# A change to a kernel

A Trainium2 kernel in Tile for eight cores. Each change is traced through the code before it is run; then its result is given, and at the end why.

## The inputs

From the reference program:

~~~python
D_MODEL = 1024
BATCH = 1
SEQ = 512
DEPTH = 1
ATTN_GROUPS = ((128, 1), (512, 4), (2048, 16))
N_ATTN_GROUPS = len(ATTN_GROUPS)
HEADS_PER_GROUP = 6
ATTN_HEADS = N_ATTN_GROUPS * HEADS_PER_GROUP
HEAD_DIM = 64
ATTN_WIDTH = ATTN_HEADS * HEAD_DIM
ATTN_OUT_WIDTH = HEADS_PER_GROUP * HEAD_DIM
REL_BUCKETS = 32
REL_MAX_DISTANCE = 2048
POOL_WINDOWS = (2, 4, 8, 16)
POOL_WIDTH = D_MODEL
POOL_GROUP = POOL_WIDTH // len(POOL_WINDOWS)
SSD_INNER = D_MODEL
SSD_HEAD_DIM = 64
SSD_HEADS = SSD_INNER // SSD_HEAD_DIM
SSD_GROUPS = 2
SSD_STATE = 128
SSD_CONV = 4
SSD_CHUNK = 128
SSD_XBC = SSD_INNER + 2 * SSD_GROUPS * SSD_STATE
D_FF = 2816
FFN_CONV = 3
N_BRANCH = 3
NORM_EPS = 1e-6
IN_SPLIT_SIZES = (ATTN_WIDTH, ATTN_WIDTH, ATTN_WIDTH, POOL_WIDTH, SSD_INNER, SSD_XBC, SSD_HEADS, N_BRANCH * D_MODEL)
IN_WIDTH = sum(IN_SPLIT_SIZES)
kernel_name = "hybrid_gated_dilattn_pool_ssd_trunk"
~~~

The reference program's inputs, by name, type and shape, before any split over the cores:

~~~text
x: bfloat16 [1, 512, 1024]
rel_bias: bfloat16 [32, 18]
ln1_g: bfloat16 [1, 1024]
w_in: bfloat16 [1, 1024, 10128]
b_gate: bfloat16 [1, 3072]
w_a: bfloat16 [1, 384, 1024]
pool_w: bfloat16 [1, 4, 256, 256]
pool_scale: bfloat16 [1, 1024]
w_b: bfloat16 [1, 1024, 1024]
ssd_conv_w: bfloat16 [1, 4, 1536]
ssd_conv_b: bfloat16 [1, 1536]
ssd_dt_bias: bfloat16 [1, 16]
ssd_a_log: bfloat16 [1, 16]
ssd_d: bfloat16 [1, 16]
ssd_norm_w: bfloat16 [1, 1024]
w_c: bfloat16 [1, 1024, 1024]
w_o: bfloat16 [1, 1024, 1024]
ln2_g: bfloat16 [1, 1024]
ffn_w_up: bfloat16 [1, 1024, 5632]
ffn_conv_w: bfloat16 [1, 3, 5632]
ffn_conv_b: bfloat16 [1, 5632]
ffn_w_down: bfloat16 [1, 2816, 1024]
final_g: bfloat16 [1024]
~~~

## The kernel

This version passes the check below. Parts that the changes do not touch are left out, as marked.

~~~python
import math
from contextlib import ExitStack
import numpy as np
import ml_dtypes
import concourse.bass as bass
from concourse import mybir
BF = mybir.dt.bfloat16
F32 = mybir.dt.float32
ALU = mybir.AluOpType
ACT = mybir.ActivationFunctionType
AX = mybir.AxisListType
GROUPS = [list(range(8))]
EPS = 1e-6
NEG = -1.0e30
BUCKETS = 32
MAXDIST = 2048
KT = 8
TOK = 512
OWN = 64
def input_shard_spec():
    eight = ("core_a", "core_b", "hbm")
    return {
        "b_gate": (None, eight),
        "ssd_dt_bias": (None, eight),
        "ssd_a_log": (None, eight),
        "ssd_d": (None, eight),
        "ffn_w_down": (None, eight, None),
    }
def _bucket(dist):
    half = BUCKETS // 2
    nf = np.maximum(dist, 1).astype(np.float32)
    large = half + (np.log(nf / np.float32(half)) / np.float32(math.log(MAXDIST / half))
                    * np.float32(BUCKETS - half)).astype(np.int32)
    return np.where(dist < half, dist, np.minimum(large, BUCKETS - 1))
# ... lines 35 to 37 left out
    for res in range(4):
# ... lines 39 to 48 left out
def _pool_bands():
    out = np.zeros((4, 128, 272), np.float32)
    k = np.arange(128)[:, None]
    t = np.arange(128)[None, :]
    for gi, w in enumerate((2, 4, 8, 16)):
        inside = ((t - k) >= 0) & ((t - k) < w)
        out[gi, :, 0:128] = inside / np.minimum(t + 1, w) - (t == k)
        out[gi, :, 128:256] = inside / w - (t == k)
        far = t[:, :16] + 128 - k
        out[gi, :, 256:272] = ((far >= 0) & (far < w)) / w
    return out.astype(ml_dtypes.bfloat16)
def kernel(tc, ins, outs):
    nc = tc.nc
    pid = nc.partition_id()
    hh = pid // 4
    res = pid % 4
    ds = bass.ds
    def mm(out, lhsT, rhs, start=True, stop=True):
        nc.tensor.matmul(out, lhsT, rhs, start=start, stop=stop)
# ... lines 68 to 70 left out
    scr = nc.dram_tensor("bias_rows", [6 * 1536], BF)
    ET = mybir.EngineType
    with ExitStack() as outer:
        outer.enter_context(tc.manual_schedule(engines={ET.PE, ET.Activation, ET.SP}))
        sb = outer.enter_context(tc.sbuf_pool(name="sb", bufs=1))
        psp = outer.enter_context(tc.psum_pool(name="ps", bufs=8))
        ctx = ExitStack()
        cur = [sb]
        def T(shape, dt, name):
            return cur[0].tile(shape, dt, name=name)
        def PS(shape=(128, 512), dt=F32, name="ps"):
            return psp.tile(list(shape), dt, name=name, tag="ps")
        pw = T([128, 4, 2, 256], BF, "pw")
        wb = T([128, KT, 1024], BF, "wb")
        wc = T([128, KT, 1024], BF, "wc")
        wa = T([96, 4, 1024], BF, "wa")
        wo = T([128, KT, 1024], BF, "wo")
        snd_p = T([128, 8, OWN], BF, "snd_p")
        snd_s = T([128, 8, OWN], BF, "snd_s")
        snd_a = T([96, 2, 8, 16], BF, "snd_a")
        snd_g = T([128, 8, 3, OWN], BF, "snd_g")
        ident = T([128, 128], BF, "ident")
        ones = T([128, 128], BF, "ones")
        mhalf = T([128, 4], F32, "mhalf")
        epsc = T([128, 1], F32, "epsc")
        pv = T([128, 64], F32, "pv")
        frow = T([8, 352], BF, "frow")
        xown = T([64, 1024], BF, "xown")
        rp = T([128, 8, OWN], BF, "rp")
        rs = T([128, 8, OWN], BF, "rs")
        ra = T([96, 8, 2, 16], BF, "ra")
        rg = T([128, 8, 3, OWN], BF, "rg")
        warm = T([128, 4], F32, "warm")
        p1 = ctx.enter_context(tc.sbuf_pool(name="p1", bufs=1))
        cur[0] = p1
        def table(func):
            nc.scalar.activation(warm[:, 1:2], warm[:, 0:1], func)
        def exchange(dst, src, pattern):
            with tc.collective(replica_groups=GROUPS, shared_outs=[dst[:]], sems=1) as cc:
                inc = cc.remote_dma_broadcast_einops(dst[:], src[:], remote_sem=cc.sems[0], rearrange=pattern)
                cc.wait_inc(cc.sems[0], inc, acquire=[dst[:]])
        def share(dst, src, pattern):
            with tc.collective(replica_groups=GROUPS, shared_outs=[d for d in dst], sems=len(dst)) as cc:
                incs = [cc.remote_dma_broadcast_einops(d, o, remote_sem=cc.sems[n], repeat=pattern)
                        for n, (d, o) in enumerate(zip(dst, src))]
                for n, d in enumerate(dst):
                    cc.wait_inc(cc.sems[n], incs[n], acquire=[d])
        SYNC = mybir.DependencyInfo(mybir.DependencyClass.Sync, mybir.DependencyReason.DATA)
        paced = []
        def load(out, in_, depth=2):
            d = nc.sync.dma_start(out=out, in_=in_)
            if len(paced) >= depth:
                tc.add_manual_dep(d.ins, paced[-depth].ins.name, SYNC, reason="paced loads")
            paced.append(d)
            return d
        xin = T([128, 4, 1024], BF, "xin")
        rows1 = T([8, 128], BF, "rows1")
        tab = T([33, 18], BF, "tab")
        nc.scalar.dma_start(out=rows1[:], in_=ins["ln1_g"][0].rearrange("(k p) -> k p", p=128))
        for t in range(4):
            nc.sync.dma_start(out=xin[:, t, :], in_=ins["x"][0, t * 128:(t + 1) * 128, :])
        W = ins["w_in"][0].rearrange("(k p) c -> p k c", p=128)
        wtri = T([128, KT, 384], BF, "wtri")
# ... lines 134 to 139 left out
        frows = PTall[0:6].rearrange("p a b c -> p (a b c)")[:, 0:1536].rearrange("p (m b) -> p m b", b=6)
# ... lines 141 to 152 left out
        load(pw[:], ins["pool_w"][0].rearrange("g (k p) d -> p g k d", p=128))
        for dst, name in ((wb, "w_b"), (wc, "w_c")):
            src = ins[name][0].rearrange("(k p) d -> p k d", p=128)
            for k in range(0, KT, 2):
                load(dst[:, k:k + 2, :], src[:, k:k + 2, :])
        A = ins["w_a"][0]
        load(wa[:, 0:2, :], A[0:192, :].rearrange("(q p) d -> p q d", p=96))
        load(wa[:, 2, :], A[256:352, :])
        load(wa[0:32, 3, :], A[352:384, :], 3)
        load(wa[32:96, 3, :], A[192:256, :], 4)
        anti8 = T([128, 128], BF, "anti8")
        tri = T([128, 128], BF, "tri")
        tgt = T([128, 128], BF, "tgt")
        negm = T([128, 4, 128], BF, "negm")
        nc.vector.memset(warm[:], 1.0)
        nc.vector.memset(epsc[:], EPS)
        nc.vector.memset(ident[:], 0.0)
        nc.vector.memset(anti8[:], 0.0)
        nc.vector.memset(tri[:], 1.0)
        nc.vector.memset(tgt[:], 1.0)
        nc.vector.memset(negm[:], 0.0)
        nc.vector.memset(ones[:], 1.0)
        nc.vector.memset(mhalf[:], -0.5)
        nc.vector.memset(tab[32:33, :], NEG)
        table(ACT.Sqrt)
        nc.gpsimd.affine_select(out=ident[:], in_=ident[:], compare_op=ALU.not_equal, fill=1.0, base=0,
                                pattern=[[-1, 128]], channel_multiplier=1)
        rows = T([16, 128], BF, "rows")
        rows2 = T([35, 128], BF, "rows2")
        head2 = T([128, 3, 2], BF, "head2")
        bands = T([128, 272], BF, "bands")
        nc.gpsimd.dma_start(out=rows[0:4, :], in_=ins["ssd_conv_w"][0][:, ds(pid * 128, 128)])
        nc.gpsimd.dma_start(out=rows[4:8, :], in_=ins["ssd_conv_w"][0][:, ds(hh * 128 + 1024, 128)])
        nc.gpsimd.dma_start(out=rows[8:12, :], in_=ins["ssd_conv_w"][0][:, ds(hh * 128 + 1280, 128)])
        nc.gpsimd.dma_start(out=rows[12:13, :], in_=ins["ssd_conv_b"][:, ds(pid * 128, 128)])
        nc.gpsimd.dma_start(out=rows[13:14, :], in_=ins["ssd_conv_b"][:, ds(hh * 128 + 1024, 128)])
        nc.gpsimd.dma_start(out=rows[14:15, :], in_=ins["ssd_conv_b"][:, ds(hh * 128 + 1280, 128)])
        nc.gpsimd.dma_start(out=head2[:, 0, :], in_=ins["ssd_dt_bias"][0].partition_broadcast(128))
        nc.gpsimd.dma_start(out=bands[:], in_=bands_d[ds(pid // 2, 1), :, :].rearrange("o p c -> (o p) c"))
        nc.gpsimd.affine_select(out=tgt[:], in_=tgt[:], compare_op=ALU.is_gt, fill=0.0, base=0,
# ... lines 193 to 205 left out
        M = T([128, 2, 512], BF, "M")
# ... lines 207 to 217 left out
        with tc.manual_schedule(engines={ET.DVE}):
            def square(t):
                if t % 2 == 0:
                    nc.vector.scalar_tensor_tensor(sgs_all[:].rearrange("p a b -> p (a b)"), xin[:, t, :], 1.0, xin[:, t, :],
                                                   op0=ALU.mult, op1=ALU.mult, accum_out=ss[:, t:t + 1])
                else:
                    nc.scalar.activation(M[:].rearrange("p a b -> p (a b)"), xin[:, t, :], ACT.Square, accum_out=ss[:, t:t + 1])
            def root(t):
                nc.scalar.activation(rstd[:, t:t + 1], ss[:, t:t + 1], ACT.Sqrt, bias=epsc[:], scale=1.0 / 1024)
                nc.vector.reciprocal(rstd[:, t:t + 1], rstd[:, t:t + 1])
                nc.vector.tensor_scalar(dgs[t][:], ident[:], rstd[:, t:t + 1], None, op0=ALU.mult)
            def flip(t):
                for half in range(2):
                    up = PS(name="ups")
                    for k in range(4):
                        kk = half * 4 + k
                        mm(up[:, k * 128:(k + 1) * 128], xin[:, t, kk * 128:(kk + 1) * 128], dgs[t][:])
                    dst = uT[:, half * 4:half * 4 + 4, t * 128:(t + 1) * 128]
                    if half == 0 or t == 3:
                        nc.vector.tensor_tensor(dst, up[:].rearrange("p (k j) -> p k j", k=4),
                                                G1[:, 4 * half:4 * half + 4].unsqueeze(2).to_broadcast([128, 4, 128]), op=ALU.mult)
                    else:
                        for k in range(4):
                            nc.scalar.activation(dst[:, k], up[:, k * 128:(k + 1) * 128], ACT.Copy, scale=G1[:, 4 + k:5 + k])
            square(0)
            root(0)
            square(1)
            root(1)
            square(2)
            square(3)
            root(2)
            root(3)
            for t in range(4):
                flip(t)
        pin = T([128, 4, 128], BF, "pin")
        dtr = T([128, 4, 2], F32, "dtr")
        for t in range(4):
            pp = PS()
            for k in range(KT):
                mm(pp[:, 0:130], uT[:, k, t * 128:(t + 1) * 128], wpd[:, k, :], start=k == 0, stop=k == KT - 1)
            nc.vector.tensor_copy(pin[:, t, :], pp[:, 0:128])
            nc.vector.tensor_tensor(dtr[:, t, :], pp[:, 128:130], head2[:, 0, :], op=ALU.add)
        dt = T([128, 4, 2], F32, "dt")
        nc.scalar.activation(dt[:], dtr[:], ACT.Softplus)
        uTr = T([128, KT, 128], BF, "uTr")
        uv = uT.rearrange("p k (j r) -> p k j r", r=4)
        pv_ps = PS([128, 1024], BF)
        nc.tensor.transpose(pv_ps[:, 0:15], rows[0:15, :], ident[0:15, 0:15])
        nc.vector.tensor_copy(pv[:, 0:15], pv_ps[:, 0:15])
        cdiag = T([128, 12, 128], BF, "cdiag")
        for i in range(12):
            nc.vector.tensor_scalar(cdiag[:, i, :], ident[:], pv[:, i:i + 1], None, op0=ALU.mult)
        for c in range(3):
            bp = PS()
            if c < 2:
                mm(bp[0:6, :], tab[:, 0:6], onehot[:, c * 512:c * 512 + 512])
            else:
                for g in (1, 2):
                    mm(bp[0:6, (g - 1) * 256:g * 256], tab[:, 6 * g:6 * g + 6], onehot[:, (3 + g) * 256:(4 + g) * 256])
            put = nc.scalar.copy if c == 0 else nc.vector.tensor_copy
            put(frows[:, :, 2 * c:2 * c + 2].rearrange("p m b -> p b m"), bp[0:6, :].rearrange("p (b m) -> p b m", b=2))
        nc.scalar.dma_start(out=scr[:].rearrange("(a b) -> a b", b=1536), in_=frows.rearrange("p m b -> p (m b)"))
        for n, name in enumerate(("pool_scale", "ssd_norm_w", "ln2_g", "final_g")):
            src = ins[name] if name == "final_g" else ins[name][0]
            nc.gpsimd.dma_start(out=rows2[n * 8:n * 8 + 8, :], in_=src.rearrange("(k p) -> k p", p=128))
        for s in range(2):
            nc.gpsimd.dma_start(out=frow[s * 4:s * 4 + 3, :], in_=ins["ffn_conv_w"][0][:, ds(pid * 352 + s * 2816, 352)])
            nc.gpsimd.dma_start(out=frow[s * 4 + 3:s * 4 + 4, :], in_=ins["ffn_conv_b"][:, ds(pid * 352 + s * 2816, 352)])
        nc.gpsimd.dma_start(out=xown[:], in_=ins["x"][0, ds(pid * 64, 64), :])
        snd_q = T([128, 2, 4, 2, 128], BF, "snd_q")
        rq = T([128, 8, 2, 128], BF, "rq")
        ebs, Ls = [], []
        def decay(h):
            bc = PS()
            for c in range(4):
                mm(bc[:, c * 128:(c + 1) * 128], abf[:, c, h:h + 1].to_broadcast([128, 128]), tri[:])
            sg = PS()
            mm(sg[:], ident[:], negm[:].rearrange("p c l -> p (c l)"), start=True, stop=False)
            for c in range(4):
                mm(sg[:, c * 128:(c + 1) * 128], abf[:, c, h:h + 1].to_broadcast([128, 128]), tri[:], start=False, stop=c == 3)
            eb = T([128, 512], BF, f"eb{h}")
            nc.scalar.activation(eb[:], bc[:], ACT.Exp)
            sgs = sgs_all[:, h, :].rearrange("p (c l) -> p c l", c=4)
            nc.vector.tensor_tensor(sgs, sg[:].rearrange("p (c l) -> p c l", c=4),
                                    acs[:, :, h].unsqueeze(2).to_broadcast([128, 4, 128]), op=ALU.subtract)
            L = T([128, 512], BF, f"L{h}")
            nc.scalar.activation(L[:], sgs_all[:, h, :], ACT.Exp)
            ebs.append(eb)
            Ls.append(L)
        def tri_proj(b, dsts):
            qp = PS()
            for k in range(KT):
                mm(qp[:], wtri[:, k, b * 128:(b + 1) * 128], uT[:, k, :], start=k == 0, stop=k == KT - 1)
            for n, (h, at) in enumerate(dsts):
                put = nc.scalar.copy if (b + n) % 2 else nc.vector.tensor_copy
                put(snd_q[:, h, :, at, :], qp[:].rearrange("p (j r) -> p r j", r=4))
        tri_proj(0, ((0, 0),))
        d32 = T([128, 1], F32, "d32")
        nc.vector.tensor_copy(d32[:], head2[:, 2, 0:1])
        A2 = T([128, 2], F32, "A2")
        nc.scalar.activation(A2[:], head2[:, 1, :], ACT.Exp)
        nc.vector.tensor_scalar(A2[:], A2[:], -1.0, None, op0=ALU.mult)
        abf = T([128, 4, 2], BF, "abf")
        nc.vector.tensor_tensor(abf[:], dt[:], A2[:].unsqueeze(1).to_broadcast([128, 4, 2]), op=ALU.mult)
        aflat = abf[:].rearrange("p c h -> p (c h)")
        tri_proj(1, ((0, 1), (1, 1)))
        tp = PS()
        mm(tp[:, 0:8], tgt[:], aflat)
        mm(tp[:, 8:16], ones[:], aflat)
        mm(tp[:, 16:24], tri[:], aflat)
        dec = T([128, 2, 4, 2], F32, "dec")
        nc.scalar.activation(dec[:].rearrange("p a c h -> p (a c h)"), tp[:, 0:16], ACT.Exp)
        acs = T([128, 4, 2], F32, "acs")
        nc.vector.tensor_copy(acs[:].rearrange("p c h -> p (c h)"), tp[:, 16:24])
        decay(0)
        tri_proj(2, ((1, 0),))
        decay(1)
        exchange(rq, snd_q[:].rearrange("p h r b j -> p (h r) b j"), "R p S b j -> S p R b j")
        table(ACT.Silu)
        nc.scalar.copy(uTr[:].unsqueeze(3), uv[:, :, :, ds(res, 1)])
        pre = T([128, 515], BF, "pre")
        preg = T([128, 2, 131], BF, "preg")
        bcs = T([128, 2, 128], BF, "bcs")
        bca = T([128, 8, 2, 128], BF, "bca")
        BC = T([128, 2, 512], BF, "BC")
        xs = T([128, 512], BF, "xs")
        zs = T([128, 512], BF, "zs")
        nc.vector.memset(pre[:, 0:3], 0.0)
        bcp = PS()
        for b in range(2):
            for k in range(KT):
                mm(bcp[:, b * 131:(b + 1) * 131], wssd[:, k, 128 + b * 128:256 + b * 128], uTp[:, k, ds(res * 128, 131)],
                   start=k == 0, stop=k == KT - 1)
        nc.vector.tensor_copy(preg[:].rearrange("p b j -> p (b j)"), bcp[:, 0:262])
# ... lines 352 to 354 left out
        nc.vector.tensor_copy(pre[:, 3:515], sp[:])
        gp = PS()
        for b in range(2):
            for j in range(4):
                mm(gp[:, b * 128:(b + 1) * 128], cdiag[:, 4 + b * 4 + j, :], preg[:, b, j:j + 128], start=j == 0, stop=j == 3)
            nc.scalar.activation(bcs[:, b, :], gp[:, b * 128:(b + 1) * 128], ACT.Silu, bias=pv[:, 13 + b:14 + b])
        share([bca[:]], [bcs[:]], "R p b j -> S p R b j")
        nc.vector.tensor_copy(BC[:].rearrange("p b (r j) -> p r b j", r=4), bca[:, ds(hh * 4, 4)])
        dps = PS()
        for m in range(4):
            mm(dps[:, m * 128:(m + 1) * 128], pin[:, m, :], bands[:, 0:128] if m == 0 else bands[:, 128:256],
               start=True, stop=m == 0)
            if m:
                mm(dps[:, m * 128:m * 128 + 16], pin[:, m - 1, :], bands[:, 256:272], start=False, stop=True)
        nc.vector.tensor_copy(snd_p[:].rearrange("p a b -> p (a b)"), dps[:])
        cp = PS()
        for j in range(4):
            mm(cp[:], cdiag[:, j, :], pre[:, j:j + 512], start=j == 0, stop=j == 3)
        nc.scalar.activation(xs[:], cp[:], ACT.Silu, bias=pv[:, 12:13])
        V2 = T([128, 192], BF, "V2")
        vt = T([128, 2, 192], BF, "vt")
        vp = PS()
        for k in range(KT):
            mm(vp[:, 0:192], uTr[:, k, :], wv2[:, k, 0:192], start=k == 0, stop=k == KT - 1)
        nc.vector.tensor_copy(V2[:, 0:128], vp[:, ds(hh * 64, 128)])
        nc.vector.tensor_copy(V2[:, 128:192], vp[:, ds(hh * -128 + 128, 64)])
        vtp = PS([128, 1024], BF)
        for n in range(4):
            nc.tensor.transpose(vtp[:, n * 128:(n + 1) * 128], rq[:, 6 + n // 2, n % 2, :], ident[:])
        vtv = vtp[:, 0:512].rearrange("p (v b j) -> p v b j", v=2, b=2)
        nc.vector.tensor_copy(vt[:, :, 0:128], vtv[:, :, 0, :])
        nc.vector.tensor_copy(vt[:, :, 128:192], vtv[:, :, 1, ds(hh * 64, 64)])
        kall = T([128, 8, 256], BF, "kall")
        vall = T([128, 8, 192], BF, "vall")
        share([kall[:], vall[:]], [rq[:, 3].rearrange("p b j -> p (b j)"), vt[:, 0, :]], "R p f -> S p R f")
        qm = T([128, 3, 128], BF, "qm")
        nc.vector.tensor_scalar(qm[:], rq[:, 0:3, 1, :], side[:], None, op0=ALU.mult)
        exchange(rp, snd_p, "R p S j -> S p R j")
        xT, BT, CT = xs[:], BC[:, 0, :], BC[:, 1, :]
        zp = PS()
        for k in range(KT):
            mm(zp[:], wssd[:, k, 384:512], uT[:, k, :], start=k == 0, stop=k == KT - 1)
        nc.scalar.activation(zs[:], zp[:], ACT.Silu)
        pv2_ps = PS([128, 1024], BF)
        nc.tensor.transpose(pv2_ps[:, 0:35], rows2[:], ident[0:35, 0:35])
        nc.vector.tensor_copy(pv[:, 15:50], pv2_ps[:, 0:35])
        PSC, NW, G2, GF, BG = (pv[:, 15:23], pv[:, 23:31], pv[:, 31:39], pv[:, 39:47], pv[:, 47:50])
        bgh = T([128, 3], F32, "bgh")
        nc.vector.tensor_scalar(bgh[:], BG, 0.5, None, op0=ALU.mult)
        xtp = PS([128, 1024], BF)
        for c in range(4):
            nc.tensor.transpose(xtp[:, c * 128:(c + 1) * 128], xT[:, c * 128:(c + 1) * 128], ident[:])
        for c in range(3):
            nc.tensor.transpose(xtp[:, 512 + c * 128:512 + (c + 1) * 128], BT[:, c * 128:(c + 1) * 128], ident[:])
        cbp = PS()
        for c in range(4):
# ... lines 411 to 419 left out
        CE = T([128, 2, 512], BF, "CE")
# ... lines 421 to 427 left out
        nc.scalar.dma_start(out=bias[:, 2], in_=bass.AP(v.tensor, v.offset, [[6, 128], [1, 768]]))
        def gate_proj(i):
            gp = PS()
            for k in range(KT):
                mm(gp[:], wgt[:, k, i * 128:(i + 1) * 128], uT[:, k, :], start=k == 0, stop=k == KT - 1)
            th = T([128, 512], BF, f"th{i}")
            nc.scalar.activation(th[:], gp[:], ACT.Tanh, bias=bgh[:, i:i + 1], scale=0.5)
            nc.vector.tensor_scalar(snd_g[:, :, i, :], th[:].rearrange("p (s j) -> p s j", s=8), 0.5, 0.5,
                                    op0=ALU.mult, op1=ALU.add)
        table(ACT.Exp)
        gate_proj(0)
        stp = PS()
        for c in range(3):
            mm(stp[:, c * 128:(c + 1) * 128], Btok[:, c, :], xcd[:, c].rearrange("p h q -> p (h q)"))
        prevf = T([128, 2, 2, 64], F32, "prevf")
        prev = T([128, 3, 2, 64], BF, "prev")
        stv = stp[:, 0:384].rearrange("p (c h q) -> p c h q", c=3, h=2)
        nc.vector.tensor_copy(prev[:, 0], stv[:, 0])
        for c in (1, 2):
            for h in range(2):
                oldh = prevf[:, 0, h] if c == 2 else prev[:, 0, h]
                nc.vector.scalar_tensor_tensor(prevf[:, c - 1, h], oldh, dec[:, 1, c, h:h + 1], stv[:, c, h],
                                               op0=ALU.mult, op1=ALU.add)
            nc.scalar.copy(prev[:, c], prevf[:, c - 1])
        k0s = T([128, 4, 256], BF, "k0s")
        v0s = T([128, 4, 192], BF, "v0s")
        nc.vector.tensor_copy(k0s[:], kall[:, ds(hh * 4, 4), :])
        nc.vector.tensor_copy(v0s[:], vall[:, ds(hh * 4, 4), :])
        def qblk(g, i):
            return rq[64 * i:64 * i + 64, g, 0, :] if i < 2 else qm[:, g, :]
        def kblk(g, i):
            return rq[64 * i:64 * i + 64, 3 + g, 0, :] if i < 2 else rq[:, 3 + g, 1, :]
        rl = T([128, 3], F32, "rl")
        sc = []
        def scores(i):
            s0 = PS()
            mm(s0[:], anti8[:], bias[:, i, :, 0:4].rearrange("p m b -> p b m"), start=True, stop=False)
            k0 = k0s[64 * i:64 * i + 64, :, 0:128] if i < 2 else k0s[:, :, 128:256]
            mm(s0[:], qblk(0, i), k0, start=False, stop=True)
            s1 = PS()
            for g in (1, 2):
                o = s1[:, (g - 1) * 128:g * 128]
                mm(o, anti8[:], bias[:, i, :, 3 + g], start=True, stop=False)
                mm(o, qblk(g, i), kblk(g, i), start=False, stop=True)
            mx = T([128, 4], F32, f"mx{i}")
            nc.vector.reduce_max(mx[:, 0:1], s0[:], axis=AX.X)
            nc.vector.reduce_max(mx[:, 1:2], s1[:, 0:256], axis=AX.X)
            nc.vector.tensor_scalar(mx[:, 2:3], mx[:, 0:1], mx[:, 1:2], -0.125, op0=ALU.max, op1=ALU.mult)
            sc.append((s0, s1, mx))
        def expo(i):
            s0, s1, mx = sc[i]
            P = Pall[:, i]
            l2 = T([128, 2], F32, f"l2{i}")
            nc.scalar.activation(P[:, 0:4].rearrange("p a b -> p (a b)"), s0[:], ACT.Exp, bias=mx[:, 2:3], scale=0.125,
                                 accum_out=l2[:, 0:1])
            nc.scalar.activation(P[:, 4:6].rearrange("p a b -> p (a b)"), s1[:, 0:256], ACT.Exp, bias=mx[:, 2:3],
                                 scale=0.125, accum_out=l2[:, 1:2])
            nc.vector.tensor_tensor(rl[:, i:i + 1], l2[:, 0:1], l2[:, 1:2], op=ALU.add)
            nc.vector.reciprocal(rl[:, i:i + 1], rl[:, i:i + 1])
        def p_transpose(i):
            ptp = PS([128, 1024], BF)
            for b in range(6):
                nc.tensor.transpose(ptp[:, b * 128:(b + 1) * 128], Pall[:, i, b, :], ident[:])
            PT = PTall[:, i]
            nc.vector.tensor_copy(PT.rearrange("p a b -> p (a b)"), ptp[:, 0:768])
            return PT
        def pv_mm(i, PT):
            for b in range(6):
                if b < 4:
                    rhs = v0s[:, b, 64 * i:64 * i + 64]
                else:
                    rhs = vt[:, 1, 64 * i:64 * i + 64] if b == 4 else V2[:, 64 * i:64 * i + 64]
                mm(ops[:, i * 64:(i + 1) * 64], PT[:, b, :], rhs, start=b == 0, stop=b == 5)
        gate_proj(1)
        scores(0)
        expo(0)
        scores(1)
        expo(1)
        yp = PS()
        for h in range(2):
            for c in range(4):
                s = slice(c * 128, (c + 1) * 128)
                o = yp[64 * h:64 * h + 64, s]
                mm(o, xc[:, c, h, :], M[:, h, s], start=True, stop=c == 0)
                if c:
                    mm(o, prev[:, c - 1, h, :], CE[:, h, s], start=False, stop=True)
        yf = T([128, 512], F32, "yf")
        nc.vector.scalar_tensor_tensor(yf[:], xT, d32[:], yp[:], op0=ALU.mult, op1=ALU.add)
        done_s = nc.vector.tensor_tensor(snd_s[:].rearrange("p a b -> p (a b)"), yf[:], zs[:], op=ALU.mult)
        exchange(rs, snd_s, "R p S j -> S p R j")
        scores(2)
        expo(2)
        gate_proj(2)
        exchange(rg, snd_g, "R p S i j -> S p R i j")
        PT0 = p_transpose(0)
        PT1 = p_transpose(1)
        ops = PS()
        pv_mm(0, PT0)
        PT2 = p_transpose(2)
        pv_mm(1, PT1)
        pv_mm(2, PT2)
        On = T([128, 3, 64], BF, "On")
        nc.vector.tensor_tensor(On[:], ops[:, 0:192].rearrange("p (i q) -> p i q", i=3),
                                rl[:].unsqueeze(2).to_broadcast([128, 3, 64]), op=ALU.mult)
        otp = PS([128, 1024], BF)
        onf = On[:].rearrange("p i q -> p (i q)")
        for a in range(2):
            nc.tensor.transpose(otp[0:96, a * 128:(a + 1) * 128], onf[:, a * 96:(a + 1) * 96], ident[:])
        done_a = nc.vector.tensor_copy(snd_a[:].rearrange("p a s j -> p (a s j)"), otp[0:96, 0:256])
        exchange(ra, snd_a, "R p a S j -> S p R a j")
        ctx.close()
        cur[0] = outer.enter_context(tc.sbuf_pool(name="p2", bufs=1, reuse_waits="tile"))
        wup = T([128, KT, 704], BF, "wup")
        wdn = T([128, 3, 1024], BF, "wdn")
        wu = ins["ffn_w_up"][0].rearrange("(k p) c -> p k c", p=128)
        paced.append(done_s)
        src = ins["w_o"][0].rearrange("(k p) d -> p k d", p=128)
        for k in (0, 2, 4, 6):
            load(wo[:, k:k + 2, :], src[:, k:k + 2, :], 1 if k < 4 else 2)
        for s in range(2):
            load(wup[:, :, s * 352:(s + 1) * 352], wu[:, :, ds(pid * 352 + s * 2816, 352)])
        def heat(n):
            hp = PS()
            for _ in range(n):
                mm(hp[:], ones[:], wb[:, 0, 0:512])
        qp = PS()
        for g in range(4):
            for m in range(2):
                for k in range(2):
                    o = (g * 2 + m) * 64
                    mm(qp[:, o:o + 64], pw[:, g, k, m * 128:(m + 1) * 128], rp[:, g * 2 + k, :], start=k == 0, stop=k == 1)
        qT = T([128, KT, OWN], BF, "qT")
        def bc8(v):
            return v.unsqueeze(2).to_broadcast([128, KT, OWN])
        def p8(ps):
            return ps[:].rearrange("p (k j) -> p k j", k=KT)
        nc.vector.tensor_tensor(qT[:], p8(qp), bc8(PSC), op=ALU.mult)
        sq = T([128, KT, OWN], BF, "sq")
        nc.scalar.activation(sq[:], rs[:], ACT.Square)
        ysw = T([128, KT, OWN], BF, "ysw")
        nc.vector.tensor_tensor(ysw[:], rs[:], bc8(NW), op=ALU.mult)
        nps = PS()
        for g in range(2):
            for k in range(4):
                mm(nps[:, g * 64:(g + 1) * 64], ones[:], sq[:, g * 4 + k, :], start=k == 0, stop=k == 3)
        ybp = PS()
        for m in range(8):
            for k in range(KT):
                mm(ybp[:, m * 64:(m + 1) * 64], wb[:, k, m * 128:(m + 1) * 128], qT[:, k, :], start=k == 0, stop=k == KT - 1)
        nrm = T([128, 2, OWN], F32, "nrm")
        nc.scalar.activation(nrm[:].rearrange("p g j -> p (g j)"), nps[:, 0:128], ACT.Sqrt, bias=epsc[:], scale=1.0 / 512)
        nc.vector.reciprocal(nrm[:], nrm[:])
        ysn = T([128, 2, 4, OWN], BF, "ysn")
        nc.vector.tensor_tensor(ysn[:], ysw[:].rearrange("p (g k) j -> p g k j", g=2),
                                nrm[:].unsqueeze(2).to_broadcast([128, 2, 4, OWN]), op=ALU.mult)
        ycp = PS()
        for m in range(8):
# ... lines 585 to 588 left out
        for k in range(KT):
            nc.tensor.transpose(xop[:, k * 64:(k + 1) * 64], xown[:, k * 128:(k + 1) * 128], ident[0:64, 0:64])
        xoT = T([128, KT, OWN], BF, "xoT")
        nc.scalar.copy(xoT[:].rearrange("p k j -> p (k j)"), xop[:, 0:512])
        gate = rg[:].rearrange("p r i j -> p (r i) j")
        t1 = T([128, KT, OWN], F32, "t1")
        t2 = T([128, KT, OWN], F32, "t2")
        nc.vector.tensor_tensor(t1[:], p8(ybp), gate[:, 8:16, :], op=ALU.mult)
        nc.vector.tensor_tensor(t2[:], p8(ycp), gate[:, 16:24, :], op=ALU.mult)
        nc.vector.tensor_tensor(t1[:], t1[:], t2[:], op=ALU.add)
        def p4(ps):
            return ps[:, 0:256].rearrange("p (k j) -> p k j", k=4)
        HALF = (slice(0, 4), slice(4, 8))
        wop = [PS(), PS()]
        for a in range(2):
            mm(wop[a][:, 0:256], ident[:], xoT[:, HALF[a]].rearrange("p k j -> p (k j)"), start=True, stop=False)
        heat(4)
        t0 = T([128, KT, OWN], F32, "t0")
        mg = T([128, KT, OWN], BF, "mg")
# ... lines 608 to 618 left out
        for kh in range(2):
            for a in range(2):
                for m in range(4):
                    for k in range(4 * kh, 4 * kh + 4):
                        mm(wop[a][:, m * 64:(m + 1) * 64], wo[:, k, (4 * a + m) * 128:(4 * a + m + 1) * 128], mg[:, k, :],
                           start=False, stop=k == KT - 1 and m == 3)
        n1p = PS()
        for a in range(2):
            nc.scalar.activation(sq1[:, HALF[a]], p4(wop[a]), ACT.Square)
            nc.vector.tensor_tensor(x1g[:, HALF[a]], p4(wop[a]), G2[:, HALF[a]].unsqueeze(2).to_broadcast([128, 4, OWN]), op=ALU.mult)
            for k in range(4 * a, 4 * a + 4):
                mm(n1p[:, 0:64], ones[:], sq1[:, k, :], start=k == 0, stop=k == KT - 1)
        nr1 = T([128, OWN], F32, "nr1")
        nc.scalar.activation(nr1[:], n1p[:, 0:64], ACT.Sqrt, bias=epsc[:], scale=1.0 / 1024)
        table(ACT.Silu)
        nc.vector.reciprocal(nr1[:], nr1[:])
        u2 = [T([128, 4, OWN], BF, f"u2{a}") for a in range(2)]
        u2a = [T([128, 8, 4, OWN], BF, f"u2a{a}") for a in range(2)]
        for a in range(2):
            last_u2 = nc.vector.tensor_tensor(u2[a][:], x1g[:, HALF[a]], nr1[:].unsqueeze(1).to_broadcast([128, 4, OWN]), op=ALU.mult)
        with tc.collective(replica_groups=GROUPS, shared_outs=[t[:] for t in u2a], sems=2) as cc:
            incs = [cc.remote_dma_broadcast_einops(u2a[a][:], u2[a][:], remote_sem=cc.sems[a], repeat="R p k j -> S p R k j")
                    for a in range(2)]
            for a in range(2):
                cc.wait_inc(cc.sems[a], incs[a], acquire=[u2a[a][:]])
        for a in range(2):
            nc.scalar.copy(x1[:, HALF[a]], p4(wop[a]))
        paced.append(last_u2)
        load(wdn[:, 0:2, :], ins["ffn_w_down"][0][0:256, :].rearrange("(k p) d -> p k d", p=128), 1)
        load(wdn[0:96, 2, :], ins["ffn_w_down"][0][256:352, :], 1)
        fv_ps = PS([128, 1024], BF)
        WID = (128, 128, 96)
        for i in range(3):
            nc.tensor.transpose(fv_ps[0:WID[i], i * 8:(i + 1) * 8], frow[:, i * 128:i * 128 + WID[i]], ident[0:8, 0:8])
        fv = T([128, 3, 8], F32, "fv")
        nc.vector.memset(fv[:], 0.0)
# ... lines 655 to 659 left out
        def up_mm(i, s, a):
            wd = WID[i]
            if a == 0:
                ups[i, s] = PS()
            for k in range(4):
                kk = 4 * a + k
                mm(ups[i, s][0:wd, :], wup[:, kk, s * 352 + i * 128:s * 352 + i * 128 + wd], u2a[a][:, :, k, :],
                   start=kk == 0, stop=kk == KT - 1)
        def ffn_conv(i, s):
            wd = WID[i]
            up = ups[i, s]
            w = lambda j: fv[0:wd, i, s * 4 + j:s * 4 + j + 1]
            H = T([128, 514], BF, f"H{i}{s}")
            nc.vector.memset(H[:, 0:2], 0.0)
            nc.scalar.copy(H[0:wd, 2:514], up[0:wd, :])
            cv = T([128, 512], F32, f"cv{i}{s}")
            nc.scalar.activation(cv[0:wd], up[0:wd, :], ACT.Identity, bias=w(3), scale=w(2))
            nc.vector.scalar_tensor_tensor(cv[0:wd], H[0:wd, 0:512], w(0), cv[0:wd], op0=ALU.mult, op1=ALU.add)
            nc.vector.scalar_tensor_tensor(cv[0:wd], H[0:wd, 1:513], w(1), cv[0:wd], op0=ALU.mult, op1=ALU.add)
            return cv
        def glu(i, ca, cv):
            wd = WID[i]
            sl = T([128, 512], BF, f"sl{i}")
            nc.scalar.activation(sl[0:wd], ca[0:wd], ACT.Silu)
            nc.vector.tensor_tensor(hT[0:wd, i, :], sl[0:wd], cv[0:wd], op=ALU.mult)
# ... lines 685 to 709 left out
        def down(m, i):
            wd = WID[i]
            mm(dps[m][:], wdn[0:wd, i, m * 128:(m + 1) * 128], hT[0:wd, i, :], start=i == 0, stop=i == 2)
# ... lines 713 to 729 left out
        def gather(n):
            rd = PS()
            for c in range(8):
                mm(rd[:, 0:128], ident[:], rcv[n][:, c].rearrange("p d j -> p (d j)"), start=c == 0, stop=c == 7)
            sl2 = slice(2 * n, 2 * n + 2)
            nc.vector.tensor_tensor(x2[:, sl2], rd[:, 0:128].rearrange("p (d j) -> p d j", d=2), x1[:, sl2], op=ALU.add)
            nc.scalar.activation(sq2[:, sl2], x2[:, sl2], ACT.Square)
            nc.vector.tensor_tensor(zf[:, sl2], x2[:, sl2], GF[:, sl2].unsqueeze(2).to_broadcast([128, 2, OWN]), op=ALU.mult)
# ... lines 738 to 752 left out
        def roots():
            for side in range(2):
                p = slice(64 * side, 64 * side + 64)
                nc.scalar.activation(r2[p], s2p[side][p, 0:1], ACT.Sqrt, bias=epsc[p], scale=1.0 / 1024)
            nc.vector.reciprocal(r2[:], r2[:])
# ... lines 758 to 762 left out
        with tc.collective(replica_groups=GROUPS, shared_outs=[t[:] for t in rcv] + [d for d, _ in pieces], sems=9) as cc:
            incs = [cc.remote_dma_broadcast_einops(rcv[n][:], part[n][:], remote_sem=cc.sems[n],
                                                   rearrange="R p d S j -> S p R d j") for n in range(4)]
            for n in range(4):
                cc.wait_inc(cc.sems[n], incs[n], acquire=[rcv[n][:]])
            gather(0)
            gather(1)
# ... lines 770 to 779 left out
            for n in (0, 1, 2, 4, 3):
                cc.wait_inc(cc.sems[4 + n], incs[n], acquire=[pieces[n][0]])
        y = T([128, 8, 512], BF, "y")
        ov = outs[0][0].rearrange("(c p) (h d) -> h p c d", p=64, h=2)
# ... lines 784 to 792 left out
~~~

## The check

Each version is built for the chip and then run in the instruction-level simulator with its race detector on. The run must end, and the outputs must be finite and agree with the reference within bounds. A version can fail by a data race, a semaphore race, a deadlock, NaN or inf, wrong values, a read of memory that it has not written, or a refusal by the build. The simulator fills memory that was never written with NaN and refuses most reads of bytes that still belong to an earlier tile. Tile gives a tile its slot at its first write; tiles of one tag take their slots in the order in which the code first writes them, while other ready work may be reordered; a deadlock over slots is found when the kernel is built. The race detector takes semaphore waits and drains, with what follows from them, as order. Queue order serves between TensorE's matmuls and transposes, except in the row-tile case below; on another engine it does not order a compute instruction's write after an earlier compute instruction's read, whatever the distance. It also counts as data races, when nothing orders them, two engines on one PSUM bank and 32-partition quadrant, reads included; two matmuls from different row tiles of one tiling mode into one bank and quadrant; and two Pool instructions in which different Q7 cores both read or both write the same 16 partitions, the cores being counted from each operand's start partition. A wait on an engine's compute instruction covers its earlier compute instructions. Most reads of SBUF or PSUM bytes last written under another tensor's name are refused, padding included.

## Change 1, to the kernel above

~~~diff
--- before.py
+++ after.py
@@ -101,6 +101,7 @@
         ra = T([96, 8, 2, 16], BF, "ra")
         rg = T([128, 8, 3, OWN], BF, "rg")
         warm = T([128, 4], F32, "warm")
+        blank = T([128, 512], BF, "blank")
         p1 = ctx.enter_context(tc.sbuf_pool(name="p1", bufs=1))
         cur[0] = p1
         def table(func):
@@ -115,6 +116,10 @@
                         for n, (d, o) in enumerate(zip(dst, src))]
                 for n, d in enumerate(dst):
                     cc.wait_inc(cc.sems[n], incs[n], acquire=[d])
+        def heat(n):
+            hp = PS()
+            for _ in range(n):
+                mm(hp[:], ones[:], blank[:])
         SYNC = mybir.DependencyInfo(mybir.DependencyClass.Sync, mybir.DependencyReason.DATA)
         paced = []
         def load(out, in_, depth=2):
@@ -167,11 +172,12 @@
         nc.vector.memset(warm[:], 1.0)
         nc.vector.memset(epsc[:], EPS)
         nc.vector.memset(ident[:], 0.0)
+        nc.vector.memset(blank[:], 0.0)
+        nc.vector.memset(ones[:], 1.0)
         nc.vector.memset(anti8[:], 0.0)
         nc.vector.memset(tri[:], 1.0)
         nc.vector.memset(tgt[:], 1.0)
         nc.vector.memset(negm[:], 0.0)
-        nc.vector.memset(ones[:], 1.0)
         nc.vector.memset(mhalf[:], -0.5)
         nc.vector.memset(tab[32:33, :], NEG)
         table(ACT.Sqrt)
@@ -239,16 +245,19 @@
                     else:
                         for k in range(4):
                             nc.scalar.activation(dst[:, k], up[:, k * 128:(k + 1) * 128], ACT.Copy, scale=G1[:, 4 + k:5 + k])
+            heat(7)
             square(0)
             root(0)
             square(1)
+            square(2)
             root(1)
-            square(2)
             square(3)
             root(2)
             root(3)
             for t in range(4):
                 flip(t)
+                if t < 2:
+                    heat(2)
         pin = T([128, 4, 128], BF, "pin")
         dtr = T([128, 4, 2], F32, "dtr")
         for t in range(4):
@@ -264,9 +273,6 @@
         pv_ps = PS([128, 1024], BF)
         nc.tensor.transpose(pv_ps[:, 0:15], rows[0:15, :], ident[0:15, 0:15])
         nc.vector.tensor_copy(pv[:, 0:15], pv_ps[:, 0:15])
-        cdiag = T([128, 12, 128], BF, "cdiag")
-        for i in range(12):
-            nc.vector.tensor_scalar(cdiag[:, i, :], ident[:], pv[:, i:i + 1], None, op0=ALU.mult)
         for c in range(3):
             bp = PS()
             if c < 2:
@@ -276,7 +282,10 @@
                     mm(bp[0:6, (g - 1) * 256:g * 256], tab[:, 6 * g:6 * g + 6], onehot[:, (3 + g) * 256:(4 + g) * 256])
             put = nc.scalar.copy if c == 0 else nc.vector.tensor_copy
             put(frows[:, :, 2 * c:2 * c + 2].rearrange("p m b -> p b m"), bp[0:6, :].rearrange("p (b m) -> p b m", b=2))
-        nc.scalar.dma_start(out=scr[:].rearrange("(a b) -> a b", b=1536), in_=frows.rearrange("p m b -> p (m b)"))
+        cdiag = T([128, 12, 128], BF, "cdiag")
+        for i in range(12):
+            nc.vector.tensor_scalar(cdiag[:, i, :], ident[:], pv[:, i:i + 1], None, op0=ALU.mult)
+        nc.gpsimd.dma_start(out=scr[:].rearrange("(a b) -> a b", b=1536), in_=frows.rearrange("p m b -> p (m b)"))
         for n, name in enumerate(("pool_scale", "ssd_norm_w", "ln2_g", "final_g")):
             src = ins[name] if name == "final_g" else ins[name][0]
             nc.gpsimd.dma_start(out=rows2[n * 8:n * 8 + 8, :], in_=src.rearrange("(k p) -> k p", p=128))
@@ -286,6 +295,9 @@
         nc.gpsimd.dma_start(out=xown[:], in_=ins["x"][0, ds(pid * 64, 64), :])
         snd_q = T([128, 2, 4, 2, 128], BF, "snd_q")
         rq = T([128, 8, 2, 128], BF, "rq")
+        bca = T([128, 8, 2, 128], BF, "bca")
+        kall = T([128, 8, 256], BF, "kall")
+        vall = T([128, 8, 192], BF, "vall")
         ebs, Ls = [], []
         def decay(h):
             bc = PS()
@@ -304,6 +316,7 @@
             nc.scalar.activation(L[:], sgs_all[:, h, :], ACT.Exp)
             ebs.append(eb)
             Ls.append(L)
+        nc.scalar.copy(uTr[:].unsqueeze(3), uv[:, :, :, ds(res, 1)])
         def tri_proj(b, dsts):
             qp = PS()
             for k in range(KT):
@@ -332,13 +345,22 @@
         decay(0)
         tri_proj(2, ((1, 0),))
         decay(1)
-        exchange(rq, snd_q[:].rearrange("p h r b j -> p (h r) b j"), "R p S b j -> S p R b j")
+        outer.enter_context(tc.manual_schedule(engines={ET.Pool}))
+        legs = outer.enter_context(ExitStack())
+        cc = legs.enter_context(tc.collective(replica_groups=GROUPS, sems=8, shared_outs=[
+            t[:] for t in (rq, bca, kall, vall, rp, rs, rg, ra)]))
+        sent = {}
+        def send(n, dst, src, **pattern):
+            sent[n] = (cc.remote_dma_broadcast_einops(dst, src, remote_sem=cc.sems[n], **pattern), dst)
+        def take(n):
+            cc.wait_inc(cc.sems[n], sent[n][0], acquire=[sent[n][1]])
+        send(0, rq[:], snd_q[:].rearrange("p h r b j -> p (h r) b j"), rearrange="R p S b j -> S p R b j")
+        take(0)
+        send(2, kall[:], rq[:, 3].rearrange("p b j -> p (b j)"), repeat="R p f -> S p R f")
         table(ACT.Silu)
-        nc.scalar.copy(uTr[:].unsqueeze(3), uv[:, :, :, ds(res, 1)])
         pre = T([128, 515], BF, "pre")
         preg = T([128, 2, 131], BF, "preg")
         bcs = T([128, 2, 128], BF, "bcs")
-        bca = T([128, 8, 2, 128], BF, "bca")
         BC = T([128, 2, 512], BF, "BC")
         xs = T([128, 512], BF, "xs")
         zs = T([128, 512], BF, "zs")
@@ -358,8 +380,7 @@
             for j in range(4):
                 mm(gp[:, b * 128:(b + 1) * 128], cdiag[:, 4 + b * 4 + j, :], preg[:, b, j:j + 128], start=j == 0, stop=j == 3)
             nc.scalar.activation(bcs[:, b, :], gp[:, b * 128:(b + 1) * 128], ACT.Silu, bias=pv[:, 13 + b:14 + b])
-        share([bca[:]], [bcs[:]], "R p b j -> S p R b j")
-        nc.vector.tensor_copy(BC[:].rearrange("p b (r j) -> p r b j", r=4), bca[:, ds(hh * 4, 4)])
+        send(1, bca[:], bcs[:], repeat="R p b j -> S p R b j")
         dps = PS()
         for m in range(4):
             mm(dps[:, m * 128:(m + 1) * 128], pin[:, m, :], bands[:, 0:128] if m == 0 else bands[:, 128:256],
@@ -367,6 +388,7 @@
             if m:
                 mm(dps[:, m * 128:m * 128 + 16], pin[:, m - 1, :], bands[:, 256:272], start=False, stop=True)
         nc.vector.tensor_copy(snd_p[:].rearrange("p a b -> p (a b)"), dps[:])
+        send(4, rp[:], snd_p[:], rearrange="R p S j -> S p R j")
         cp = PS()
         for j in range(4):
             mm(cp[:], cdiag[:, j, :], pre[:, j:j + 512], start=j == 0, stop=j == 3)
@@ -384,12 +406,14 @@
         vtv = vtp[:, 0:512].rearrange("p (v b j) -> p v b j", v=2, b=2)
         nc.vector.tensor_copy(vt[:, :, 0:128], vtv[:, :, 0, :])
         nc.vector.tensor_copy(vt[:, :, 128:192], vtv[:, :, 1, ds(hh * 64, 64)])
-        kall = T([128, 8, 256], BF, "kall")
-        vall = T([128, 8, 192], BF, "vall")
-        share([kall[:], vall[:]], [rq[:, 3].rearrange("p b j -> p (b j)"), vt[:, 0, :]], "R p f -> S p R f")
+        send(3, vall[:], vt[:, 0, :], repeat="R p f -> S p R f")
+        take(1)
+        nc.vector.tensor_copy(BC[:].rearrange("p b (r j) -> p r b j", r=4), bca[:, ds(hh * 4, 4)])
+        take(2)
+        take(3)
+        take(4)
         qm = T([128, 3, 128], BF, "qm")
         nc.vector.tensor_scalar(qm[:], rq[:, 0:3, 1, :], side[:], None, op0=ALU.mult)
-        exchange(rp, snd_p, "R p S j -> S p R j")
         xT, BT, CT = xs[:], BC[:, 0, :], BC[:, 1, :]
         zp = PS()
         for k in range(KT):
@@ -448,7 +472,7 @@
                 oldh = prevf[:, 0, h] if c == 2 else prev[:, 0, h]
                 nc.vector.scalar_tensor_tensor(prevf[:, c - 1, h], oldh, dec[:, 1, c, h:h + 1], stv[:, c, h],
                                                op0=ALU.mult, op1=ALU.add)
-            nc.scalar.copy(prev[:, c], prevf[:, c - 1])
+            nc.vector.tensor_copy(prev[:, c], prevf[:, c - 1])
         k0s = T([128, 4, 256], BF, "k0s")
         v0s = T([128, 4, 192], BF, "v0s")
         nc.vector.tensor_copy(k0s[:], kall[:, ds(hh * 4, 4), :])
@@ -498,11 +522,11 @@
                 else:
                     rhs = vt[:, 1, 64 * i:64 * i + 64] if b == 4 else V2[:, 64 * i:64 * i + 64]
                 mm(ops[:, i * 64:(i + 1) * 64], PT[:, b, :], rhs, start=b == 0, stop=b == 5)
-        gate_proj(1)
         scores(0)
         expo(0)
         scores(1)
         expo(1)
+        gate_proj(1)
         yp = PS()
         for h in range(2):
             for c in range(4):
@@ -514,42 +538,9 @@
         yf = T([128, 512], F32, "yf")
         nc.vector.scalar_tensor_tensor(yf[:], xT, d32[:], yp[:], op0=ALU.mult, op1=ALU.add)
         done_s = nc.vector.tensor_tensor(snd_s[:].rearrange("p a b -> p (a b)"), yf[:], zs[:], op=ALU.mult)
-        exchange(rs, snd_s, "R p S j -> S p R j")
+        send(5, rs[:], snd_s[:], rearrange="R p S j -> S p R j")
         scores(2)
         expo(2)
-        gate_proj(2)
-        exchange(rg, snd_g, "R p S i j -> S p R i j")
-        PT0 = p_transpose(0)
-        PT1 = p_transpose(1)
-        ops = PS()
-        pv_mm(0, PT0)
-        PT2 = p_transpose(2)
-        pv_mm(1, PT1)
-        pv_mm(2, PT2)
-        On = T([128, 3, 64], BF, "On")
-        nc.vector.tensor_tensor(On[:], ops[:, 0:192].rearrange("p (i q) -> p i q", i=3),
-                                rl[:].unsqueeze(2).to_broadcast([128, 3, 64]), op=ALU.mult)
-        otp = PS([128, 1024], BF)
-        onf = On[:].rearrange("p i q -> p (i q)")
-        for a in range(2):
-            nc.tensor.transpose(otp[0:96, a * 128:(a + 1) * 128], onf[:, a * 96:(a + 1) * 96], ident[:])
-        done_a = nc.vector.tensor_copy(snd_a[:].rearrange("p a s j -> p (a s j)"), otp[0:96, 0:256])
-        exchange(ra, snd_a, "R p a S j -> S p R a j")
-        ctx.close()
-        cur[0] = outer.enter_context(tc.sbuf_pool(name="p2", bufs=1, reuse_waits="tile"))
-        wup = T([128, KT, 704], BF, "wup")
-        wdn = T([128, 3, 1024], BF, "wdn")
-        wu = ins["ffn_w_up"][0].rearrange("(k p) c -> p k c", p=128)
-        paced.append(done_s)
-        src = ins["w_o"][0].rearrange("(k p) d -> p k d", p=128)
-        for k in (0, 2, 4, 6):
-            load(wo[:, k:k + 2, :], src[:, k:k + 2, :], 1 if k < 4 else 2)
-        for s in range(2):
-            load(wup[:, :, s * 352:(s + 1) * 352], wu[:, :, ds(pid * 352 + s * 2816, 352)])
-        def heat(n):
-            hp = PS()
-            for _ in range(n):
-                mm(hp[:], ones[:], wb[:, 0, 0:512])
         qp = PS()
         for g in range(4):
             for m in range(2):
@@ -562,6 +553,45 @@
         def p8(ps):
             return ps[:].rearrange("p (k j) -> p k j", k=KT)
         nc.vector.tensor_tensor(qT[:], p8(qp), bc8(PSC), op=ALU.mult)
+        ybp = PS()
+        for m in range(8):
+            for k in range(KT):
+                mm(ybp[:, m * 64:(m + 1) * 64], wb[:, k, m * 128:(m + 1) * 128], qT[:, k, :], start=k == 0, stop=k == KT - 1)
+        yb = T([128, KT, OWN], F32, "yb")
+        nc.scalar.copy(yb[:].rearrange("p k j -> p (k j)"), ybp[:])
+        PT0 = p_transpose(0)
+        PT1 = p_transpose(1)
+        ops = PS()
+        pv_mm(0, PT0)
+        gate_proj(2)
+        send(6, rg[:], snd_g[:], rearrange="R p S i j -> S p R i j")
+        PT2 = p_transpose(2)
+        pv_mm(1, PT1)
+        pv_mm(2, PT2)
+        On = T([128, 3, 64], BF, "On")
+        nc.vector.tensor_tensor(On[:], ops[:, 0:192].rearrange("p (i q) -> p i q", i=3),
+                                rl[:].unsqueeze(2).to_broadcast([128, 3, 64]), op=ALU.mult)
+        otp = PS([128, 1024], BF)
+        onf = On[:].rearrange("p i q -> p (i q)")
+        for a in range(2):
+            nc.tensor.transpose(otp[0:96, a * 128:(a + 1) * 128], onf[:, a * 96:(a + 1) * 96], ident[:])
+        done_a = nc.vector.tensor_copy(snd_a[:].rearrange("p a s j -> p (a s j)"), otp[0:96, 0:256])
+        send(7, ra[:], snd_a[:], rearrange="R p a S j -> S p R a j")
+        take(5)
+        take(6)
+        take(7)
+        ctx.close()
+        cur[0] = outer.enter_context(tc.sbuf_pool(name="p2", bufs=1, reuse_waits="tile"))
+        wup = T([128, KT, 704], BF, "wup")
+        wdn = T([128, 3, 1024], BF, "wdn")
+        wu = ins["ffn_w_up"][0].rearrange("(k p) c -> p k c", p=128)
+        paced.append(done_s)
+        src = ins["w_o"][0].rearrange("(k p) d -> p k d", p=128)
+        for k in (0, 2, 4, 6):
+            load(wo[:, k:k + 2, :], src[:, k:k + 2, :], 1 if k < 4 else 2)
+        for s in range(2):
+            load(wup[:, :, s * 352:(s + 1) * 352], wu[:, :, ds(pid * 352 + s * 2816, 352)])
+        table(ACT.Sqrt)
         sq = T([128, KT, OWN], BF, "sq")
         nc.scalar.activation(sq[:], rs[:], ACT.Square)
         ysw = T([128, KT, OWN], BF, "ysw")
@@ -570,10 +600,6 @@
         for g in range(2):
             for k in range(4):
                 mm(nps[:, g * 64:(g + 1) * 64], ones[:], sq[:, g * 4 + k, :], start=k == 0, stop=k == 3)
-        ybp = PS()
-        for m in range(8):
-            for k in range(KT):
-                mm(ybp[:, m * 64:(m + 1) * 64], wb[:, k, m * 128:(m + 1) * 128], qT[:, k, :], start=k == 0, stop=k == KT - 1)
         nrm = T([128, 2, OWN], F32, "nrm")
         nc.scalar.activation(nrm[:].rearrange("p g j -> p (g j)"), nps[:, 0:128], ACT.Sqrt, bias=epsc[:], scale=1.0 / 512)
         nc.vector.reciprocal(nrm[:], nrm[:])
@@ -593,7 +619,7 @@
         gate = rg[:].rearrange("p r i j -> p (r i) j")
         t1 = T([128, KT, OWN], F32, "t1")
         t2 = T([128, KT, OWN], F32, "t2")
-        nc.vector.tensor_tensor(t1[:], p8(ybp), gate[:, 8:16, :], op=ALU.mult)
+        nc.vector.tensor_tensor(t1[:], yb[:], gate[:, 8:16, :], op=ALU.mult)
         nc.vector.tensor_tensor(t2[:], p8(ycp), gate[:, 16:24, :], op=ALU.mult)
         nc.vector.tensor_tensor(t1[:], t1[:], t2[:], op=ALU.add)
         def p4(ps):
@@ -636,6 +662,7 @@
         u2a = [T([128, 8, 4, OWN], BF, f"u2a{a}") for a in range(2)]
         for a in range(2):
             last_u2 = nc.vector.tensor_tensor(u2[a][:], x1g[:, HALF[a]], nr1[:].unsqueeze(1).to_broadcast([128, 4, OWN]), op=ALU.mult)
+        legs.close()
         with tc.collective(replica_groups=GROUPS, shared_outs=[t[:] for t in u2a], sems=2) as cc:
             incs = [cc.remote_dma_broadcast_einops(u2a[a][:], u2[a][:], remote_sem=cc.sems[a], repeat="R p k j -> S p R k j")
                     for a in range(2)]
~~~

### Trace

1. Hunks in order.
   - `blank` [128,512] BF (1024 B) is added in `sb`. A local `heat` uses tag "ps".
   - The `ones` memset moves up and a `blank` memset is added.
   - `heat(7)` and two `heat(2)` are added; `square(2)` moves before `root(1)`.
   - The `cdiag` build moves after the `frows` puts; the `scr` write moves from the Activation queue to Pool.
   - `bca`, `kall`, `vall` are created earlier; the `uTr` copy moves up.
   - Six exchanges and two shares become one open collective with 8 semaphores, `send`/`take`, and Pool in manual order.
   - The `prev` copy goes to VectorE; `gate_proj(1)` and `gate_proj(2)` move.
   - `qp`, `qT`, `ybp` move before `ctx.close()`. A new `yb` [128,8,64] F32 takes 2048 B.
   - `table(ACT.Sqrt)` is added; `t1` reads `yb`; `legs.close()` comes after `last_u2`.

2. Does `heat(7)` read unwritten bytes? `nc.vector.memset(blank[:], 0.0)` and `nc.vector.memset(ones[:], 1.0)` both precede it in the code, under those names. The operands are BF [128,128] and [128,512], and the output is 512 fp32, one bank. Each matmul has start=True, so the seven overwrite one another. `hp` has no reader and its slot frees after its matmuls. The old `heat`, which read `wb`, is removed; `heat(4)` now binds to the new one.

3. Can the front order cycle? VectorE runs square0, root0, square2, reciprocal1, diag1, then root2, root3. Activation runs sqrt0, square1, sqrt1, square3, sqrt2, sqrt3. Reciprocal1 waits for sqrt1, which waits for square1. Square2 needs only `xin` and the `sgs_all` scratch. No arrow points backward.

4. `cdiag` is written before the `gp` and `cp` matmuls. The `scr` write reads `frows` after its three puts. Its readers are bias DMAs on the Activation queue. The Trainium skill says queues do not order DMAs, so this rests on a completion semaphore. Tile tracks the dependency through `scr`, a named DRAM tensor. The hand-built read `bass.AP(v.tensor, v.offset, ...)` names a tensor too; the definition of `v` is left out. A Pool DMA of BF to BF is legal.

5. `uTr[:]` is copied from `uv` after all flips, which fill every column of `uT`. Its reader `vp` comes later.

6. Semaphores. Indices 0..7 map to rq, bca, kall, vall, rp, rs, rg, ra. Each is sent once and taken once, with `sent[n][0]` as the expected count. No two legs share a semaphore, so an early increment of one cannot satisfy another. The name `cc` is rebound only at the next collective, after `take(7)`.

7. Pool order is send0, take0, send2, send1, send4, send3, take1, take2, take3, take4, send5, send6, send7, take5, take6, take7. Does a send need a later take?
   - send2 reads `rq[:, 3]`, acquired by take0.
   - send1 needs `bcs`, made from `preg` and `cdiag`.
   - send4 needs `snd_p` from `dps`.
   - send3 needs `vt`, from transposes of `rq`. The PE work in front is bcp, sp, gp, dps, cp, vp, and none of it reads `BC`.
   - send5 needs `BC`, taken at 1.
   - send7 needs `k0s` and `v0s`, taken at 2 and 3.
   - send6 needs `gate_proj(2)`, which stands before it.
   Every core sends leg n before taking it, so no cross-core cycle appears.

8. Do reads precede acquisition? The `BC` copy follows `take(1)`. `qm` reads `rq` after take0. `k0s` and `v0s` follow takes 2 and 3. `qp` reads `rp` after take4. `rs`, `rg` and `ra` are read only after takes 5 to 7. Each closes by its own `acquire`.

9. PSUM slots. scores(0) opens s0 and s1, which expo(0) reads; the pair of scores(1) is the same. Then come gp, yp, s0, s1, qp, ybp, ptp0, ptp1, ops, gp, ptp2, otp. `ops` waits longest: two tiles, gp and ptp2, come before its reader. `ybp` is drained by `nc.scalar.copy` before ptp0, and no longer stays live to `t1`. Eight slots hold this, with every reader standing before the eighth following tile.

10. `qT` uses `PSC`, a slice of `pv` filled from `pv2_ps` earlier. `bc8` and `p8` are still defined before use. `wb` and `pw` were loaded on SP early. The `prev` copy reads SBUF fp32 and writes BF on VectorE, which is legal.

11. `yb` is created while `cur[0]` is `p1`, then `ctx.close()` runs, and `t1` reads `yb` afterwards. Is the read spoiled? The p2 tiles before `t1` in code are wup 11264 B, wdn 6144 B, sq, ysw, ysn and xoT of 1024 B each, nrm 512 B, then t1 and t2, about 26 KiB. `yb` comes near the end of p1, behind xin 8192, wtri 6144, snd_q, rq, bca, kall of 4096 each and much more. If p2 starts at p1's base, nothing written before `t1` reaches `yb`. Releases depend on all of a tile's accessors, and the new pool has `reuse_waits="tile"`, so a later overlapping tile should wait for the `t1` read. Whether the builder refuses a tile used after its pool closes is not shown; this remains the main doubt.

12. Shared outputs `rq`, `bca`, `kall`, `vall` also lie in p1 while `legs` is still open. Takes 0 to 3 have received every remote write before `ctx.close()`, so nothing further lands there. `legs.close()` stands behind `last_u2`, which needs neither `wup` nor `wdn`, so even a release held until then makes no visible cycle.

13. Space: `sb` grows by 1024 B and p1 by `yb` 2048 plus `qT` 1024. Allocations in left-out lines prevent a total.

14. Weighing: no certain fault follows from the printed lines. The riskiest access is the `yb` read after `ctx.close()`, closed by the accessor-based release and `reuse_waits="tile"`. Should it fail, a stale-tile read is likeliest, with a build refusal or lack of space next. The forecast is a pass, with moderate confidence.

Verdict before the run: it passes the check (chance of passing: 60 in 100).

### Result

The version deadlocked.

~~~text
concourse.bass_interp.DeadlockException: Deadlock detected!
Core 0, ins I-898, BassTilePoolBoundary (release boundary of pool p1) from kernel.py::583 deadlocked waiting for instruction I-1007, InstTensorTensor from kernel.py::622 to complete in instruction I-898
Core 0, ins I-898, BassTilePoolBoundary (release boundary of pool p1) from kernel.py::583 deadlocked waiting for instruction I-1621, BassTileRelease from test.py::544 to start in instruction I-898
Core 0, ins I-899, BassTilePoolBoundary (alloc boundary of pool p2) from kernel.py::584 deadlocked waiting for instruction I-898, BassTilePoolBoundary (release boundary of pool p1) from kernel.py::583 to start in instruction I-899
Core 0, ins I-908, InstDMACopy from kernel.py::126 deadlocked waiting for instruction I-899, BassTilePoolBoundary (alloc boundary of pool p2) from kernel.py::584 to complete in instruction I-908
Core 0, ins I-909, InstDMACopy from kernel.py::126 deadlocked waiting for instruction I-899, BassTilePoolBoundary (alloc boundary of pool p2) from kernel.py::584 to complete in instruction I-909
Core 0, ins I-909, InstDMACopy from kernel.py::126 deadlocked waiting for instruction I-908, InstDMACopy from kernel.py::126 to start in instruction I-909
Core 0, ins I-912, InstActivation from kernel.py::596 deadlocked waiting for instruction I-899, BassTilePoolBoundary (alloc boundary of pool p2) from kernel.py::584 to complete in instruction I-912
Core 0, ins I-914, InstTensorTensor from kernel.py::598 deadlocked waiting for instruction I-899, BassTilePoolBoundary (alloc boundary of pool p2) from kernel.py::584 to complete in instruction I-914
Core 0, ins I-916, InstMatmult from kernel.py::67 deadlocked waiting 
~~~

## Trying a fix

The message, cut at its last line, begins with I-898, the release boundary of p1 at line 583, `ctx.close()`. It waits for I-1007, the tensor_tensor at line 622, `t1[:], yb[:], gate[:, 8:16, :]`, and for release I-1621, likely that of `yb`. The change creates `yb` while `cur[0]` is `p1`, but reads it after the close. `t1` belongs to p2, whose alloc boundary I-899 waits for I-898. So p1 waits for `t1`, `t1` for p2, and p2 for p1. The loads and `sq` merely queue behind I-899. The creation line of `yb` set it off. A repair can give `yb` a pool that outlives its reader. `sb` does so and keeps the early `ybp` drain; `t1` cannot move up, since it needs `rg`. No other p1 tile is read after the close in printed lines.

~~~diff
--- before.py
+++ after.py
@@ -103,4 +103,5 @@
         warm = T([128, 4], F32, "warm")
         blank = T([128, 512], BF, "blank")
+        yb = T([128, KT, OWN], F32, "yb")
         p1 = ctx.enter_context(tc.sbuf_pool(name="p1", bufs=1))
         cur[0] = p1
@@ -558,5 +559,4 @@
             for k in range(KT):
                 mm(ybp[:, m * 64:(m + 1) * 64], wb[:, k, m * 128:(m + 1) * 128], qT[:, k, :], start=k == 0, stop=k == KT - 1)
-        yb = T([128, KT, OWN], F32, "yb")
         nc.scalar.copy(yb[:].rearrange("p k j -> p (k j)"), ybp[:])
         PT0 = p_transpose(0)
~~~

With `yb` in `sb`, the boundary of p1 no longer depends on an instruction of p2, so the printed circle opens. The 2048 bytes move from p1 to `sb`: the total beside p1 stays, and the total beside p2 grows by 2048, which likely fits. `legs.close()` still follows the close of p1, though I-898 names no wait on it. No part of the kernel has run, so a race or wrong value may still show. A pass is more likely than not. Chance of passing: 72 in 100.

The patched version passed the check.

The run confirms that moving `yb` to `sb` cures the fault; the patched version was not run on a chip. The change keeps its early drain of `ybp`, and 2048 bytes stay taken beside p2. "`t1` cannot move up, since it needs `rg`" is false: `send(6` and `take(6)` stand before the close, so it could, with `t1` in `sb`. `legs.close()` stayed where it was, so no other place needs mending.

## Why change 1 failed

The release boundary of a pool waits for the accessors of its tiles, and the alloc boundary of the next pool on its bytes waits for that release; the message shows both edges. The edge that closes the circle, from I-1007 to I-899, is not in the part of the message that is printed; it follows from the write of `t1`, a `p2` tile, and I-912 and I-914 show the same wait. Before the change, the `t1` line read `ybp`, a PSUM tile, and so held nothing in `p1`. The passing run shows that the open `legs`, which shares `rq`, `bca`, `kall` and `vall`, does not block the boundary, so I-1621 was likely the release of `yb`.

On a chip. The build stops while the instructions are being ordered, so no program exists and nothing reaches a chip.

The trace in hindsight. Step 11 went wrong. It found the `yb` read after `ctx.close()` and said that "a later overlapping tile should wait for the `t1` read", but never asked what that read itself waits for. The awaited read is itself a writer of the waiting pool. The byte offsets were beside the point, because the two boundaries cover whole pools.

Step 12 came to a conclusion that the run bears out, but for a wrong reason. `last_u2` need not touch `wup` or `wdn`: it writes `u2`, a `p2` tile, so a release held until then would close a cycle. The patched version passed with `legs.close()` unmoved, so no release that the boundary needs is held until then.

Step 1 miscounts: the change replaces five exchanges (`rq`, `rp`, `rs`, `rg`, `ra`) and two shares, which carry three broadcasts, and so eight legs. Steps 7 and 12 treat each `take` as a Pool wait or a receipt; `cc.wait_inc` executes nothing here and makes later accesses of the acquired buffer wait. Step 14 ranked a stale read first among the possible failures and did not name a deadlock.

To carry over. When a change moves work across a pool close, check that no tile of the closed pool is used afterwards by an instruction that reads or writes a tile of the next pool on its bytes, or that has to wait for one that does. A tile that has to be read by such an instruction belongs in a pool that stays open until that read.
